# A change to a kernel

A Trainium2 kernel in raw Bass. Each change is traced through the code before it is run; then its result is given, and at the end why.

## The inputs

From the reference program:

~~~python
D_MODEL = 2048
BATCH = 1
SEQ = 256
DEPTH = 2
DEC_BATCH = 8
DEC_SEQ = 8
PAST_LEN = 2048
PAGE_SIZE = 128
N_META = 16
N_EVEN = (DEPTH + 1) // 2
N_ODD = DEPTH // 2
D_A = D_MODEL // 2
H_A = 8
BS_A = D_A // H_A
CONV_A = 4
C_RG = 8.0
D_B = D_MODEL // 2
H_B = 8
DK_B = D_B // H_B
DV_B = D_B // H_B
CHUNK_B = 64
LB_FLOOR = 1e-30
D_C = D_MODEL // 2
GROUP_C = 16
G_C = D_C // GROUP_C
P_C = 64
D_FF = ((8 * D_MODEL // 3 + 127) // 128) * 128
CONV_F = 3
EPS = 1e-6
EVEN_SPLITS = (D_A, D_A, D_B, D_B, D_B, D_B)
EVEN_SPLIT_IDX = tuple(int(v) for v in np.cumsum(EVEN_SPLITS)[:-1])
kernel_name = "hybrid_rglru_hgrn2_s5_convffn_step"
F32 = jnp.float32
~~~

The reference program's inputs, by name, type and shape:

~~~text
x_prompt: float32 [1, 256, 2048]
x_sample: float32 [8, 8, 2048]
state_a_conv: float32 [1, 8, 3, 1024]
state_a_h: float32 [1, 8, 1024]
state_b_S: float32 [1, 8, 8, 128, 128]
state_c_re: float32 [1, 8, 64, 64]
state_c_im: float32 [1, 8, 64, 64]
state_ffn_conv: float32 [2, 8, 2, 5504]
meta_tokens: float32 [16, 2048]
g_mix: float32 [2, 2048]
w_in_e: float32 [1, 2048, 6144]
conv_a_w: float32 [1, 4, 1024]
conv_a_b: float32 [1, 1024]
w_ra: float32 [1, 8, 128, 128]
b_ra: float32 [1, 8, 128]
w_ia: float32 [1, 8, 128, 128]
b_ia: float32 [1, 8, 128]
lam_a: float32 [1, 1024]
lb_logits: float32 [1, 1024]
gn_b: float32 [1, 1024]
w_out_e: float32 [1, 2048, 2048]
w_in_c: float32 [1, 2048, 1024]
lam_re: float32 [1, 64, 64]
lam_im: float32 [1, 64, 64]
log_dt: float32 [1, 64]
bmat_re: float32 [1, 64, 64, 16]
bmat_im: float32 [1, 64, 64, 16]
cmat_re: float32 [1, 64, 16, 64]
cmat_im: float32 [1, 64, 16, 64]
d_skip: float32 [1, 1024]
w_glu_v: float32 [1, 1024, 2048]
w_glu_g: float32 [1, 1024, 2048]
g_ffn: float32 [2, 2048]
w_up: float32 [2, 2048, 5504]
w_gate: float32 [2, 2048, 5504]
conv_f_w: float32 [2, 3, 5504]
conv_f_b: float32 [2, 5504]
w_down: float32 [2, 5504, 2048]
g_final: float32 [2048]
~~~

## The kernel

This version passes the check below. Parts that the changes do not touch are left out, as marked.

~~~python
import numpy as np
import concourse.bass as bass
from concourse import mybir
from contextlib import ExitStack
F32 = mybir.dt.float32
F32R = mybir.dt.float32r
U32 = mybir.dt.uint32
ALU = mybir.AluOpType
ACT = mybir.ActivationFunctionType
ds = bass.ds
P = 128
D = 2048
DC = D // P
META, SEQ = 16, 256
TP = META + SEQ
NS, LS = 8, 8
# ... lines 17 to 27 left out
G5, C5, P5 = 64, 16, 64
PAIRS = G5 // 2
CH = 16
STEP = 4
BLK = 1 + CH + NS
XW = STEP * BLK
QUARTER = PAIRS // 4
DEAD = META - 2
PCH = TP // CH
# ... lines 37 to 46 left out
BANK_CREDIT = 3
# ... lines 48 to 64 left out
    def then(self, ins):
        ins.then_inc(self.sem, 1)
        self.k += 1
        if self.i is None:
            self.eng.wait_ge(self.sem, self.base + self.k)
        else:
            self.eng.wait_ge(self.sem, self.i * self.per + (self.base + self.k))
# ... lines 72 to 87 left out
class Phase:
# ... lines 89 to 95 left out
    def group(self, i, r):
        return i * self.groups + (self.group0 + r)
    def bank(self, r):
        return r % self.banks
def plan():
# ... lines 101 to 104 left out
    rows += ffn(0) + [("win", 4, 4, 2, 2), ("glu", 8, 4, 4, 4)] + ffn(1)
# ... lines 106 to 125 left out
def build(nc, a, o):
    PH, _ = plan()
    ctx = ExitStack()
    with ctx:
# ... lines 130 to 143 left out
        sq = sb("sq", [P, T])
# ... lines 145 to 157 left out
        def union(at, *items):
            out = []
            for name, shape in items:
                t, at = place(name, shape, at)
                out.append(t)
            return out
        xin, rows = union(at_u, ("xin", [P, 3, D]), ("rows", [P, 9, P]))
        (XA, CT, IG, AA, HH, GA, Q, FZ, V, GB, SB, K, FM, QF, W, OB, TK, TV, TVM, WR, SS, SR, FE, FT, AV, AL, EM, M4, SEL, OT, QS) = union(
            at_u, ("XA", [P, 363]), ("CT", [P, 363]), ("IG", [P, T]), ("AA", [P, T]), ("HH", [P, T]), ("GA", [P, T]),
            ("Q", [P, T]), ("FZ", [P, T]), ("V", [P, T]), ("GB", [P, T]), ("SB", [P, T]), ("K", [P, 3 * P]),
            ("FM", [P, T]), ("QF", [P, T]), ("W", [P, T]), ("OB", [P, T]), ("TK", [P, 3, P]), ("TV", [P, 3, P]),
            ("TVM", [P, NS // 2, P]), ("WR", [P, 2, P]), ("SS", [P, NS, P]), ("SR", [P, P]), ("FE", [P, NS]),
            ("FT", [P, 368]), ("AV", [P, 2, AVW]), ("AL", [P, T - 2 * P]), ("EM", [P, 339]), ("M4", [P, NS // 2]), ("SEL", [P, 8 * LS]), ("OT", [P, P]),
            ("QS", [P, 2 * P]))
        slot_bytes = 2 * T * 4
        AT01 = AV[:, :, 0:P]
        AX = AV[:, 0, P:2 * P]
        ENDS = (AV[:, 0, 2 * P:2 * P + CH], AV[:, 1, P:P + CH])
        QS_PAST = (QS[:, 0:160].rearrange("p (q x) -> p q x", x=40)[:, :, 0:LS], QS[:, 152:248].rearrange("p (q x) -> p q x", x=24)[:, :, 0:LS])
        sqj, tsq, tss, DG = union(0, ("sqj", [P, 3, 4, D // 4]), ("tsq", [P, 3, 4]), ("tss", [P, 4]), ("DG", [P, 3, P]))
        XC, RT = union(14 * slot_bytes, ("XC", [P, T]), ("RT", [P, T]))
        UPW = 2 + TP + NS * (2 + LS)
        UP, CV, GT, AC, SF, NCF, srow, orow = union(
            at_u, ("UP", [P, UPW]), ("CV", [P, UPW]), ("GT", [P, T]), ("AC", [P, T]),
            ("SF", [P, NS * 2, FFC]), ("NCF", [P, 1 + NS, 2, FFC]), ("srow", [P, 6, P]), ("orow", [P, 7, P]))
        BT, BX, st5 = union(0, ("BT", [P, 8, STEP, 2, P]), ("BX", [P, 2, 8, P]), ("st5", [P, NS, 2, PAIRS]))
        cq, = union(14 * slot_bytes, ("cq", [P, PAIRS, C5]))
        cp, = union(at_u + 11424, ("cp", [P, PAIRS, C5]))
        m0, m1 = union(0, ("m0", [P, 2, 2 * QUARTER * BLK]), ("m1", [P, 2, 2 * QUARTER * BLK]))
        SCt, g0, g1 = union(8 * slot_bytes, ("SCt", [P, 2, PAIRS, PCH]), ("g0", [P, 2, 3, 4, PAIRS]), ("g1", [P, 2, 3, 4, PAIRS]))
        ys5, = union(8 * slot_bytes + 4352, ("ys5", [P, YS_RING, T]))
        CT3 = BX.rearrange("p r j n -> p (r j) n").rearrange("p (j r) n -> p j r n", r=2)
        xs, CT4, SC, fin5 = union(at_h, ("xs", [P, 2, PAIRS, XW]), ("CT4", [P, 8, 2, P]), ("SC", [P, PCH, 2, PAIRS]),
                                  ("fin5", [P, 1 + NS, 2, PAIRS]))
        io5o, = union(4 * 16 * P * STEP, ("io5o", [2 * PAIRS, 9, P]))
        U5, K5 = union(at_u, ("U5", [P, 8, STEP * XW]), ("K5", [P, STEP, 8, 2 * C5]))
        sp5, = union(at_u, ("sp5", [P, SPREAD_RING, 2, QUARTER, 4, CH]))
        sq5, = union(at_u + 4 * 8 * STEP * XW, ("sq5", [P, 2, QUARTER, 3, CH]))
        bp, bq = union(at_u + 4 * 8 * STEP * XW, ("bp", [P, PAIRS, C5]), ("bq", [P, PAIRS, C5]))
        A64 = ncva.rearrange("p s r c -> p (s r c)")[:, 0:3 * PAIRS].rearrange("p (k q) -> p k q", k=3)
        at_f = at_u + 18080
        CT1, CT2, C0, B2, AP5, eye5 = union(
# ... lines 200 to 205 stand in the diff
                                ("Bn", [P, 2, PAIRS, C5]))
        CX, = union(at_f, ("CX", [P, 2, 8, P]))
        CTs5 = (CT1, CT2, CT3, CT4)
        GS, VT = union(at_u, ("GS", [P, T]), ("VT", [P, T]))
        yo, GF, XL, S2, s2 = union(at_h, ("yo", [P, 3, D]), ("GF", [P, 2 * P]), ("XL", [P, 2 * P]), ("S2", [P, 2 * P]), ("s2", [P, 1]))
        yg, sql, rs3 = union(at_u, ("yg", [P, 2, T]), ("sql", [P, T]), ("rs3", [P, 3]))
        wide = [ctx.enter_context(nc.psum_tensor(f"banks{4 * i}", [P, 4, 512], F32)) for i in range(2)]
        bank = [wide[i // 4][:, i % 4, :] for i in range(8)]
        BA = (bank[3], bank[4])
        BM = (bank[5], bank[6])
        BO = bank[7]
        XB = (*bank[1:5], bank[6], bank[0])
        RB = (bank[5], bank[3], bank[4], bank[6])
        TB = bank[4:8]
        landed = [sem(f"landed{s}") for s in range(RING)]
        rounded = sem("rounded")
        split = sem("split")
        used = sem("used")
        evac = sem("evac")
        h_hi, h_lo = sem("h_hi"), sem("h_lo")
        act_hi, act_lo = sem("act_hi"), sem("act_lo")
        ssq_added = sem("ssq_added")
        ms_done = sem("ms_done")
        ms_inv = sem("ms_inv")
        rstd = sem("rstd")
        dchain, pchain = sem("dchain"), sem("pchain")
        consts_in, gains_in, rows_in = sem("consts_in"), sem("gains_in"), sem("rows_in")
        x_in = [sem(f"x_in{g}") for g in range(4)]
        rows_t, rows_c = sem("rows_t"), sem("rows_c")
        x_t, tok_sq, diag_made = sem("x_t"), sem("tok_sq"), sem("diag_made")
        once = sem("once")
        lam_v, lam_a = sem("lam_v"), sem("lam_a")
        out_dma = sem("out_dma")
        sg, sk, gated = sem("sg"), sem("sk"), sem("gated")
        lv_ready, lv_done, lv_taken = sem("lv_ready"), sem("lv_done"), sem("lv_taken")
        ks_end, tvm, masks_made, qs_zero = sem("ks_end"), sem("tvm"), sem("masks_made"), sem("qs_zero")
        conv_in, ct, xc, gates, gates_read = sem("conv_in"), sem("ct"), sem("xc"), sem("gates"), sem("gates_read")
        aa, th, t_in, mu, b_ready, ga, oa = sem("aa"), sem("th"), sem("t_in"), sem("mu"), sem("b_ready"), sem("ga"), sem("oa")
        kt, tk_copied = sem("kt"), sem("tk_copied")
        vt, tv_copied, sr_copied = sem("vt"), sem("tv_copied"), sem("sr_copied")
        past_read, past_copied_out, past_q = sem("past_read"), sem("past_copied_out"), sem("past_q")
        u_ready, s_done, inter = sem("u_ready"), sem("s_done"), sem("inter")
# ... lines 248 to 252 left out
        in5, a5v, a5a, t5, x5, x5a, x5v, st_in = (sem(n) for n in ("in5", "a5v", "a5a", "t5", "x5", "x5a", "x5v", "st_in"))
# ... lines 254 to 311 left out
        PIECES = [(t, slice(64 if t == 2 else 0, P), slice(c, c + D // 2)) for t in (0, 1, 2) for c in (0, D // 2)]
        NORMS = {"head": 0, "up00": 1, "win": 2, "up10": 3, "final": 4}
        def by_block(t):
            prompt = t[:, 0:TP].rearrange("p (c i e) -> p e i c", i=CH // STEP, e=STEP)
            return prompt[:, :, 1:4, :], prompt[:, :, 0, :], t[:, TP:T].rearrange("p (s b e) -> p e b s", b=LS // STEP, e=STEP)
        def blocked(t):
            steps = t.rearrange("p (e x) -> p e x", e=STEP)
            late = steps[:, :, 0:3 * BLK].rearrange("p e (i x) -> p e i x", x=BLK)
            return (late[:, :, :, 0:PCH], steps[:, :, 3 * BLK:3 * BLK + PCH],
                    steps[:, :, BLK:3 * BLK].rearrange("p e (b x) -> p e b x", x=BLK)[:, :, :, PCH:BLK])
        def diagonal(t, g):
            return t.rearrange("p a b (q g c) -> p (a b) q g c", q=4, g=2)[g * P5:(g + 1) * P5, :, :, g, :]
        def power(k, plane):
            return AP5[:, plane, k, :].unsqueeze(2).to_broadcast([P, PAIRS, C5])
        def times_power(eng, st, src, k, r, first, second, planes, j0=0, j1=8):
            q = slice(4 * j0, 4 * j1)
            eng.tensor_tensor(first, src[:, r, q], power(k, 1)[:, q], ALU.mult)
            st.then(eng.tensor_tensor(second, src[:, 1 - r, q], power(k, planes[r])[:, q], ALU.mult))
        def into_blocks(eng, first, second, plane):
            for g in range(2):
                rowsl = slice(g * P5, (g + 1) * P5)
                to = plane.rearrange("p j (q g c) -> p j q g c", q=4, g=2)[rowsl, :, :, g, :]
                view = lambda t: t[rowsl].rearrange("p (j q) c -> p j q c", q=4)
                ins = eng.tensor_tensor(to, view(first), view(second), ALU.add)
            return ins
        OF_B, OF_C = (0, 2), (2, 0)
        def take_x(copy, j):
            src = wide[(j + 1) % 2]
            dst = xs[:, :, 4 * j:4 * j + 4, :].rearrange("p r q x -> p q r x")
            x = src[:, :, 0:2 * XW].rearrange("p q (r x) -> p q r x", r=2)
            copy(dst[:, :, :, BLK:BLK + PCH], x[:, :, :, 0:PCH])
            copy(dst[:, :, :, 2 * BLK:XW], x[:, :, :, BLK:3 * BLK])
            return copy(dst[:, :, :, 0:BLK], x[:, :, :, 3 * BLK:XW])
        @block.sync
        def _(e):
# ... lines 347 to 354 left out
            ph = ph_head = PH["head"]
# ... lines 356 to 368 left out
            for t in range(8):
                load(PH["wout"], t // 4, t % 4, a["w_out_e"][0], 8 * (t // 4), 8, t % 4 * P)
            with e.Fori(2, 8) as i:
                for j in range(4):
                    load(PH["wout"], i, j, a["w_out_e"][0], 8 * (j % 2), 8, i * (2 * P) + (j // 2) * P)
            def ffn(l):
                for p, (f0, n) in enumerate(PARTS):
                    with e.Fori(0, n) as i:
                        for j in range(4):
                            load(PH[f"up{l}{p}"], i, j, a["w_up" if j < 2 else "w_gate"][l], 8 * (j % 2), 8, i * P + f0 * P)
                    with e.Fori(0, 8) as i:
                        for j in range(4):
                            k0, kn = halves(n)[j // 2]
                            load(PH[f"down{l}{p}"], i, j, a["w_down"][l], f0 + k0, kn, i * (2 * P) + j % 2 * P)
            ffn(0)
            with e.Fori(0, 4) as i:
                for j in range(4):
                    load(PH["win"], i, j, a["w_in_c"][0], 8 * (j % 2), 8, i * (2 * P) + (j // 2) * P)
            with e.Fori(0, 8) as i:
                for j in range(4):
                    load(PH["glu"], i, j, a["w_glu_v" if j % 2 == 0 else "w_glu_g"][0], 0, 8, i * (2 * P) + (j // 2) * P)
            ffn(1)
            yp, ys = o["y_prompt"][0], o["y_sample"].rearrange("s t d -> (s t) d")
            e.wait_ge(used, PH["up12"].tile(PH["up12"].bodies - 1, 3) + 1 + CREDIT)
            e.dma_start(GF[64:P, :], a["g_final"][D - 2 * P:D].partition_broadcast(64)).then_inc(gf_in, 16)
            for done, n, k in ((by_dve, 1, 0), (by_act, 1, 2), (by_dve, 2, 1), (by_dve, 3, 3), (by_dve, 4, 4), (by_act, 2, 5)):
                t, rowsl, cols = PIECES[k]
                e.wait_ge(done, n)
                e.dma_start(ys[:, cols] if t == 2 else yp[t * P:(t + 1) * P, cols], yo[rowsl, t, cols]).then_inc(out_dma, 16)
        @block.scalar
        def _(e):
            sc = nc.scalar
            def round_tile(ph, i, j):
                e.wait_ge(landed[j % RING], (ph.slot_use(i, j) + 1) * 16)
                e.wait_ge(used, ph.tile(i, j) + 1 + RING)
                sc.activation(wh[:, j % RING, :], raw[:, j % RING, :], ACT.Copy).then_inc(rounded, 1)
            def hi_of_x(ph, i, r, g, c):
                e.wait_ge(evac, ph.group(i, r) + 1 + BANK_CREDIT)
                sc.activation(part(h, c, 0), one(X, c), ACT.Copy, scale=prm[:, ds(c + g, 1)]).then_inc(h_hi, 1)
# ... lines 408 to 415 left out
            def row_columns(q):
# ... lines 417 to 419 left out
                sc.activation(prm[:, c0:c0 + w], RB[q % 4][:, 0:w], ACT.Copy).then_inc(rows_c, 1)
            def round_first(j):
                e.wait_ge(landed[j], 16)
                sc.activation(wh[:, j, :], raw[:, j, :], ACT.Copy).then_inc(rounded, 1)
            row_columns(0)
            e.wait_ge(rows_c, 1)
            for g in range(4):
                for c in range(4 * g, 4 * g + 4):
                    e.wait_ge(x_t, c + 1)
                    sc.activation(h[:, c, 0, :], XB[c % 6][:, 0:T], ACT.Copy, scale=col("g_mix", c)).then_inc(h_hi, 1)
# ... lines 430 to 446 left out
            ph = ph_head = PH["head"]
            def head(i, ended):
                n = i + 1
                for j in range(12):
# ... lines 451 to 455 left out
                    if j == 1:
                        e.wait_ge(evac, ph.group(i, 0) + 1 + BANK_CREDIT)
# ... lines 458 to 463 left out
                    if j == 8:
# ... lines 465 to 467 left out
                        for r in range(2):
                            c0 = TP + r * 4 * LS
                            ins = sc.activation(QS_PAST[r], QF[:, c0:c0 + 4 * LS].rearrange("p (q w) -> p q w", q=4), ACT.Copy)
                        ins.then_inc(past_q, 1)
                        e.wait_ge(vt, n)
                        sc.activation(TV[:, 0:2, :], BO[:, 0:256].rearrange("p (a n) -> p a n", a=2), ACT.Copy)
                        sc.activation(TV[0:80, 2, :], BO[0:80, 256:384], ACT.Copy).then_inc(tv_copied, 1)
                    if j == 9:
                        e.wait_ge(evac, ph.group(i, 4) + 1 + BANK_CREDIT)
# ... lines 477 to 484 left out
                    if j == 11:
# ... lines 486 to 488 left out
                        sc.activation(OT[:], BO[:, 0:P], ACT.Copy).then_inc(past_copied_out, 1)
            def keys_taken(i):
                e.wait_ge(kt, i + 1)
                sc.activation(TK[:, 0:2, :], BM[0][:, 0:256].rearrange("p (a n) -> p a n", a=2), ACT.Copy)
                sc.activation(TK[0:80, 2, :], BM[0][0:80, 256:384], ACT.Copy).then_inc(tk_copied, 1)
            def gate_made(i):
                e.wait_ge(evac, ph_head.group(i, 5) + 1 + BANK_CREDIT)
# ... lines 496 to 501 left out
            def output_taken(i):
                e.wait_ge(inter, i + 2)
                sc.activation(OB[:], BO[:, 0:T], ACT.Copy)
                sc.activation(W[:], BO[:, 0:T], ACT.Square).then_inc(oo, 1)
            def end_of(i, j):
# ... lines 507 to 510 left out
                if j == 1:
                    e.wait_ge(u_ready, i * 3 + 3)
                    e.wait_ge(s_out, i * 32 + 16)
                    sc.activation(SR[:], BA[0][:, 0:P], ACT.Copy).then_inc(sr_copied, 1)
                if j == 2:
                    e.wait_ge(oa, n)
                    sc.activation(part(act, i * 2, 0), HH[:], ACT.Copy).then_inc(act_hi, 1)
# ... lines 518 to 520 left out
                if j == 6:
                    e.wait_ge(ob, n)
                    sc.activation(part(act, i * 2 + 1, 0), OB[:], ACT.Copy).then_inc(act_hi, 1)
# ... lines 524 to 528 left out
            first = PH["wout"]
# ... lines 530 to 542 left out
            ph = PH["wout"]
# ... lines 544 to 552 left out
            def past_copied(l, qs):
                for q in qs:
                    w = min(P, 688 - q * P)
                    e.wait_ge(sf_t, l * 6 + q + 1)
                    sc.activation(SF.rearrange("p a f -> p (a f)")[:, q * P:q * P + w], TB[q % 4][:, 0:w], ACT.Copy).then_inc(sf_c, 1)
            def last_copied(l, qs):
                for q in qs:
                    w = min(P, 774 - q * P)
                    e.wait_ge(nc_t, 3 + l * 7 + q + 1)
                    sc.activation(orow[0:w, q, :], TB[q % 4][0:w, 0:P], ACT.Copy).then_inc(nc_c, 1)
            with e.Fori(2, 4) as i:
                wout(i)
            for q in range(3):
                w = (P, 216 - P, 72)[q]
                e.wait_ge(nc_t, q + 1)
                sc.activation(orow[0:w, q, :], TB[q][0:w, 0:P], ACT.Copy).then_inc(nc_c, 1)
# ... lines 569 to 579 left out
            def to_tokens(ph, i, j):
                r = j % 2
                if j >= 2:
                    e.wait_ge(evac, ph.group(i, r) + 1 + BANK_CREDIT)
                    e.wait_ge(y_t, i * 2 + (r + 1))
                    sc.activation(yg[:, r, :], one(X, i * 2 + r), ACT.Copy, scale=prm[:, ds(i * 2 + (COL["g_final"] + r), 1)]).then_inc(yg_done, 1)
                elif not (isinstance(i, int) and i == 0):
                    e.wait_ge(y_t, i * 2 + (r + 1))
                    sc.activation(yo[:, :, ds(i * (2 * P) + (r - 2) * P, P)], bank[2 + r][:, 0:3 * P].rearrange("p (t n) -> p t n", t=3), ACT.Copy) \
                        .then_inc(y_c, 1)
            def ffn(l, gnext):
                for p, (f0, n) in enumerate(PARTS):
                    ph = PH[f"up{l}{p}"]
                    cc = l * FFC + f0
                    def up(i, first=False):
                        for j in range(4):
# ... lines 596 to 606 left out
                            if j == 3:
                                e.wait_ge(prod, i + (cc + 1))
                                sc.activation(part(act, i, 0), AC[:], ACT.Copy).then_inc(act_hi, 1)
# ... lines 610 to 613 left out
                    ph = PH[f"down{l}{p}"]
# ... lines 615 to 645 left out
            def poles(b, j):
# ... lines 647 to 653 left out
                    e.wait_ge(a5v, 3)
                    sc.activation(r5[:, 10, :], r5[:, 9, :], ACT.Sin)
                    sc.activation(r5[:, 11, :], r5[:, 9, :], ACT.Sin, scale=0.5).then_inc(a5a, 1)
                if (b, j) == (4, 0):
                    e.wait_ge(t5, 2)
                    for r in range(2):
                        for hb in range(2):
                            for g in range(2):
                                rowsl = slice(g * P5, (g + 1) * P5)
                                src = bank[3 + 2 * r + hb][rowsl].rearrange("p (q g c) -> p q g c", g=2, c=C5)[:, :, g, :]
                                sc.activation(C0[rowsl, r, 16 * hb:16 * hb + 16, :], src, ACT.Copy)
                    e.wait_ge(t5, 3)
                    sc.activation(st5.rearrange("p s r k -> p (s r k)"), bank[2], ACT.Copy).then_inc(c0_made, 1)
            def store_last(l):
                store_rows(orow, conv_row_parts(774, 86), o["p_f_conv"][l].rearrange("s r (c p) -> (s r c) p", p=P),
                           o["s_f_conv"][l].rearrange("s r (c p) -> (s r c) p", p=P))
            ffn(0, COL["g_mix"] + DC)
            ph = PH["win"]
            for i in range(4):
                for j in range(4):
                    if (i, j) == (3, 2):
                        e.wait_ge(k_made, 1)
                        e.wait_ge(c4_made, 1)
                        for g in range(2):
                            ins = sc.activation(K5.rearrange("p k j n -> p (k j) n")[:, :, g * C5:(g + 1) * C5],
                                                bank[2].rearrange("p (m c) -> p m c", c=C5), ACT.Copy, scale=masks[:, g:g + 1])
                        ins.then_inc(k_spread, 1)
                    round_tile(ph, i, j)
                    if i == 0 and j == 1:
                        norm_root(NORMS["win"])
                    if (i, j) in BX_COPIED:
                        k = BX_COPIED.index((i, j))
                        for b in range(4):
                            r, hb = b // 2, b % 2
                            e.wait_ge(bt_t, 4 * k + b + 1)
                            sc.activation(BT[:, 4 * hb:4 * hb + 4, k, r, :], bank[3 + b].rearrange("p (j n) -> p j n", j=4),
                                          ACT.Copy).then_inc(bt_c, 1)
            for j in range(8):
                e.wait_ge(x5, j + 1)
                take_x(lambda to, x: sc.activation(to, x, ACT.Copy), j).then_inc(x5a, 1)
            e.wait_ge(ct4_zero, 1)
            for g in range(2):
# ... lines 696 to 702 stand in the diff
            e.wait_ge(quarters, 1)
            sc.activation(SCt[:, :, :, 0:PCH:4], SC[:, 0:PCH:4].rearrange("p c r q -> p r q c"), ACT.Copy).then_inc(fourth, 1)
            sc.activation(fin5[:, 0], SC[:, PCH - 1], ACT.Copy).then_inc(fin_made, 1)
            e.wait_ge(kconv, 1)
            e.wait_ge(carried, 1)
            e.wait_ge(fourth, 1)
            def ends(u):
                q = slice(u * QUARTER, (u + 1) * QUARTER)
                sc.activation(sp5[:, u % SPREAD_RING, :, :, 3, :], SCt[:, :, q, 0:CH], ACT.Copy).then_inc(ends5, 1)
            for u in range(SPREAD_RING):
                ends(u)
            for k in range(8):
                e.wait_ge(y_made, k + 1)
                if k >= YS_RING:
                    e.wait_ge(act_lo, 16 + FFC + k - YS_RING + 1)
                ys = ys5[:, k % YS_RING]
                for to, x in zip(by_block(ys), blocked(bank[(4 + k) % 8][:, 0:STEP * XW])):
                    order = "p e i c -> p c i e" if len(to.shape) == 4 else "p e c -> p c e"
                    ins = sc.activation(to.rearrange(order), x.rearrange(order), ACT.Gelu_apprx_tanh)
                ins.then_inc(y5g, 1)
                e.wait_ge(y5g, k + 1)
                sc.activation(act[:, k, 0, :], ys, ACT.Copy).then_inc(act_hi, 1)
                if k == 1:
                    ends(3)
            ph = PH["glu"]
            def glu(i):
                for j in range(4):
                    if j % 2:
                        e.wait_ge(used, ph.tile(i, j) + 1 + CREDIT)
                        sc.activation(GS[:], bank[j][:, 0:T], ACT.Sigmoid).then_inc(gsig, 1)
                    round_tile(ph, i, j)
                    if j % 2:
                        hi_of_x(ph, i, j, COL["g_ffn"] + DC, i * 2 + j // 2)
            with e.Fori(0, 4) as i:
                glu(i)
            for b, (s0, n) in enumerate(((0, 4), (4, 4), (8, 1))):
                e.wait_ge(fs_t, b + 1)
                sc.activation(io5o[:, s0:s0 + n, :].rearrange("p s n -> p (s n)"), TB[b][0:2 * PAIRS, 0:n * P], ACT.Copy).then_inc(fs_c, 1)
            e.wait_ge(fs_c, 3)
            for r, (np_, ns_) in enumerate((("p_c_re", "s_c_re"), ("p_c_im", "s_c_im"))):
                e.dma_start(o[np_][0, 0].rearrange("(q g) p -> q (g p)", g=2), io5o[32 * r:32 * r + 32, 0, :]).then_inc(out_dma, 16)
                e.dma_start(o[ns_][0].rearrange("s (q g) p -> q s (g p)", g=2), io5o[32 * r:32 * r + 32, 1:9, :]).then_inc(out_dma, 16)
            glu(4)
            past_copied(1, range(0, 4))
            glu(5)
            past_copied(1, range(4, 6))
            with e.Fori(6, 8) as i:
                glu(i)
            e.wait_ge(out_dma, 16 * (STORES_A + STORES_F + STORES_C))
            ffn(1, None)
            ph = PH["down12"]
            for j in range(2):
                to_tokens(ph, 7, j)
            for r in range(2):
                e.wait_ge(evac, ph.group(7, r) + 1 + BANK_CREDIT)
                e.wait_ge(y_t, DC - 1 + r)
                sc.activation(yg[:, r, 0:TP], X[:, DC - 2 + r, 0:TP], ACT.Copy, scale=col("g_final", DC - 2 + r)).then_inc(yg_done, 1)
                if r == 0:
                    sc.activation(rs[:, 0:1], ones[:, 0:1], ACT.Sqrt)
            for r in range(2):
                e.wait_ge(y_t, DC + 1 + r)
                sc.activation(yo[:, 0:2, (DC - 2 + r) * P:(DC - 1 + r) * P], bank[2 + r][:, 0:2 * P].rearrange("p (t n) -> p t n", t=2), ACT.Copy) \
# ... lines 765 to 769 left out
            def scaled(k):
                t, rowsl, cols = PIECES[k]
                sc.activation(yo[rowsl, t, cols], yo[rowsl, t, cols], ACT.Copy, scale=rs3[rowsl, t:t + 1]).then_inc(by_act, 1)
# ... lines 773 to 781 left out
        def _(e):
            gp = nc.gpsimd
            st = Steps(e, pchain)
            def square(xc):
                st.then(gp.tensor_tensor(sq[:], xc, xc, ALU.mult))
                gp.tensor_tensor(ssq[:], ssq[:], sq[:], ALU.add).then_inc(ssq_added, 1)
            e.wait_ge(once, 1)
            e.wait_ge(rows_t, 9)
            with e.Fori(0, HEADS) as i:
# ... lines 791 to 798 left out
                e.wait_ge(evac, PH["head"].group(i, 1) + 1 + BANK_CREDIT)
                e.wait_ge(inter, i + 1)
                gp.tensor_tensor(QF[:], Q[:], FM[:], ALU.mult).then_inc(lv_ready, 1)
                for s in range(1, NLV - 1):
# ... lines 803 to 811 left out
                    if s == 6:
                        e.wait_ge(s_done, i * NS + NS)
                        e.wait_ge(s_out, i * 32 + 16)
                        f = decays(8)[:, 2 * PCH:2 * PCH + NS]
# ... lines 816 to 819 left out
                gp.tensor_tensor(K[:, 0:TP - CH], K[:, 0:TP - CH], decays(CH)[:, PCH - 1:PCH].to_broadcast([P, TP - CH]), ALU.mult)                     .then_inc(ks_end, 1)
# ... lines 821 to 829 left out
            def squares(ph, groups, norm):
                e.wait_ge(ms_done, norm)
                st.then(gp.memset(ssq[:], 0.0))
                bodies = ph.bodies - (norm == 4)
                with e.Fori(0, bodies) as i:
                    st.enter(i, 2)
                    for r in range(2):
                        e.wait_ge(evac, ph.group(i, groups[r]) + 1 + BANK_CREDIT)
# ... lines 838 to 840 left out
                if norm == 4:
                    e.wait_ge(evac, ph.group(bodies, groups[0]) + 1 + BANK_CREDIT)
                    e.wait_ge(ssq_added, norm * DC - 2)
                    st.then(gp.tensor_tensor(sq[:, 0:TP], X[:, DC - 2, 0:TP], X[:, DC - 2, 0:TP], ALU.mult))
                    gp.tensor_tensor(ssq[:, 0:TP], ssq[:, 0:TP], sq[:, 0:TP], ALU.add).then_inc(ssq_added, 1)
# ... lines 846 to 853 left out
            squares(PH["wout"], (0, 1), 1)
            e.wait_ge(ms_done, 2)
# ... lines 856 to 859 left out
                e.dma_start(Bn[:, r], a[n][0].rearrange("(q g) p c -> (g p) q c", g=2)).then_inc(in5, 16)
            for r, n in enumerate(("cmat_re", "cmat_im")):
                e.dma_start(CN[:, r], a[n][0].rearrange("(j g) c p -> (g c) j p", g=8)).then_inc(in5, 16)
            for r, n in enumerate(("state_c_re", "state_c_im")):
                e.dma_start(io5[32 * r:32 * r + 32], a[n][0].rearrange("s (q g) p -> q s (g p)", g=2)).then_inc(in5, 16)
            e.wait_ge(a_made, 1)
            def pole_product(to, a, b):
                gp.tensor_tensor(tw5[:, 0], a[0], b[0], ALU.mult)
                st.then(gp.tensor_tensor(tw5[:, 1], a[1], b[1], ALU.mult))
                st.then(gp.tensor_tensor(to[0], tw5[:, 0], tw5[:, 1], ALU.subtract))
                gp.tensor_tensor(tw5[:, 0], a[0], b[1], ALU.mult)
                st.then(gp.tensor_tensor(tw5[:, 1], a[1], b[0], ALU.mult))
                st.then(gp.tensor_tensor(to[1], tw5[:, 0], tw5[:, 1], ALU.add))
            at = lambda n: (AP5[:, 1, n], AP5[:, 2, n])
            for n, (a5, b5) in enumerate(((0, 0), (1, 0), (1, 1), (3, 3), (4, 3), (4, 4), (6, 6), (7, 6))):
                pole_product(at(n + 1), at(a5), at(b5))
            pole_product((A64[:, 1], A64[:, 2]), at(7), at(7))
            st.then(gp.tensor_scalar(AP5[:, 0], AP5[:, 2], -1.0, None, ALU.mult))
            st.then(gp.tensor_scalar(A64[:, 0], A64[:, 2], -1.0, None, ALU.mult))
            gp.tensor_copy(tw5[:, 0], AP5[:, 1, 0]).then_inc(ap_made, 1)
            e.wait_ge(ap_made, 1)
            e.wait_ge(c0_made, 1)
            for n, to in ((1, CT1), (2, CT2)):
                st.then(gp.memset(to[:], 0.0))
                for r in range(2):
                    times_power(gp, st, C0, n - 1, r, cp[:], cq[:], OF_C)
                    st.then(into_blocks(gp, cp, cq, to[:, :, r, :]))
            squares(PH["down02"], (0, 1), 2)
            e.wait_ge(evac, PH["win"].group(0, 0) + BANK_CREDIT)
            e.wait_ge(out_dma, 16 * (STORES_A + STORES_F))
            gp.memset(U5[:], 0.0).then_inc(u5_zero, 1)
            gp.tensor_tensor(skip5[:], eye5[:].unsqueeze(1).to_broadcast([P, 8, C5]),
                             prm[:, COL["d_skip"]:COL["d_skip"] + 8].unsqueeze(2).to_broadcast([P, 8, C5]), ALU.mult).then_inc(skip_made, 1)
            st.then(gp.memset(BX[:], 0.0))
            for g in range(2):
                rowsl = slice(g * P5, (g + 1) * P5)
                ins = gp.tensor_copy(diagonal(BX, g), B2[rowsl].rearrange("p r (j q) c -> p (r j) q c", q=4))
            ins.then_inc(bx_made, 1)
            e.wait_ge(bx_made, 1)
            ip, iq = (BT[:, :, STEP - 1, r, 0:4 * C5].rearrange("p j (q c) -> p j q c", q=4) for r in range(2))
            for k in range(1, STEP):
                times_power(gp, st, B2, k - 1, 0, bp[:], bq[:], OF_B)
# ... lines 902 to 907 stand in the diff
                    rowsl = slice(g * P5, (g + 1) * P5)
                    to = BX[:, 1].rearrange("p j (q g c) -> p j q g c", q=4, g=2)[rowsl, :, :, g, :]
# ... lines 910 to 931 stand in the diff
            squares(PH["glu"], (1, 3), 3)
            squares(PH["down12"], (0, 1), 4)
        @block.vector
        def _(e):
            v = nc.vector
            st = Steps(e, dchain)
            def split_tile(ph, i, j):
                e.wait_ge(rounded, ph.tile(i, j) + 1 + RING)
                v.tensor_tensor(wl[:, j % RING, :], raw[:, j % RING, :], wh[:, j % RING, :].bitcast(F32), ALU.subtract) \
                    .then_inc(split, 1)
            def multiplied(ph, i, j):
                e.wait_ge(used, ph.tile(i, j) + 1 + CREDIT)
            def lo_of_x(c, g, hn):
                e.wait_ge(h_hi, hn)
                hi = part(h, c, 0).bitcast(F32)
                v.scalar_tensor_tensor(out=part(h, c, 1), in0=one(X, c), scalar=prm[:, ds(c + g, 1)], in1=hi,
                                       op0=ALU.mult, op1=ALU.subtract).then_inc(h_lo, 1)
            def norm_inverse(n):
                e.wait_ge(ms_done, n + 1)
                st.then(v.tensor_scalar(rs[:], BO[:, 0:T], 1.0 / D, EPS, ALU.mult, ALU.add))
                v.reciprocal(rs[:], rs[:]).then_inc(ms_inv, 1)
                e.wait_ge(rstd, n + 1)
            v.memset(tiny[:, 11, 0:1], 0.0).then_inc(split, CREDIT)
            v.memset(tiny[:, 11, 1:2], 0.0).then_inc(used, CREDIT)
            v.memset(tiny[:, 11, 2:3], 0.0).then_inc(evac, BANK_CREDIT)
            v.memset(tiny[:, 11, 3:4], 0.0).then_inc(inter, 1)
            v.memset(tiny[:, 11, 4:5], 0.0).then_inc(s_done, NS)
            v.memset(tiny[:, 11, 5:6], 0.0).then_inc(s_out, 16)
            v.memset(tiny[:, 11, 6:7], 0.0).then_inc(y_t, 2)
            v.memset(tiny[:, 11, 7:8], 0.0).then_inc(y_c, 2)
            v.memset(ones[:], 1.0)
            v.memset(AV[:], 0.0)
            v.memset(AL[:], 0.0)
            v.memset(QS[:], 0.0).then_inc(qs_zero, 1)
            e.wait_ge(consts_in, 16)
            for w in EM_AT:
                n = P // (2 * w)
                at = EM_AT[w]
                st.then(v.tensor_reduce(EM[:, at:at + n], halves_of(ident[:], w, 0), mybir.AxisListType.X, ALU.add))
                v.tensor_copy(EM[:, at + n:at + 2 * n], EM[:, at:at + n])
                if w <= 8:
                    n3 = 40 // w if w < 8 else 1
# ... lines 974 to 1029 left out
            ph = ph_head = PH["head"]
            def take(i, dst, r):
                multiplied(ph, i, 2 * r + 1)
                v.tensor_tensor(dst, bank[ph.bank(r)][:, 0:T], rs[:], ALU.mult).then_inc(evac, 1)
                e.wait_ge(evac, ph.group(i, r) + 1 + BANK_CREDIT)
            def head(i, ended):
# ... lines 1036 to 1065 left out
                for j in range(12):
# ... lines 1067 to 1087 left out
                    if j == 7:
# ... lines 1089 to 1091 left out
                        v.tensor_tensor(XAs[:, :, 3:3 + LS], samples(pv), samples(rs), ALU.mult).then_inc(evac, 1)
# ... lines 1093 to 1160 left out
            def add_to_x(ph, i, r, j, b=None):
                c = i * 2 + r
                multiplied(ph, i, j)
                v.tensor_tensor(one(X, c), one(X, c), bank[ph.bank(r) if b is None else b][:, 0:T], ALU.add).then_inc(evac, 1)
# ... lines 1165 to 1167 left out
            first = PH["wout"]
# ... lines 1169 to 1180 left out
            ph = PH["wout"]
# ... lines 1182 to 1189 left out
            def poles(b, j):
# ... lines 1191 to 1232 left out
                if (b, j) == (2, 3):
                    e.wait_ge(t5, 1)
                    az = bank[2][:, 0:4 * PAIRS].rearrange("p (k n) -> p k n", k=4)
                    v.tensor_copy(AP5[:, 1, 0, :], az[:, 0, :])
                    v.tensor_copy(AP5[:, 2, 0, :], az[:, 1, :]).then_inc(a_made, 1)
                    zb = lambda k: az[:, 2 + k, :].unsqueeze(2).to_broadcast([P, PAIRS, C5])
# ... lines 1239 to 1250 left out
            def ffn(l, gnext, norm_next):
                for p, (f0, n) in enumerate(PARTS):
                    ph = PH[f"up{l}{p}"]
# ... lines 1254 to 1256 left out
                    def up(i, first=False):
                        for j in range(4):
# ... lines 1259 to 1266 left out
                            if j == 1:
# ... lines 1268 to 1270 left out
                                v.tensor_tensor(UPs[:, :, 2:2 + LS], samples(pv), samples(rs), ALU.mult).then_inc(evac, 1)
# ... lines 1272 to 1281 left out
                            if j == 3:
                                multiplied(ph, i, 3)
                                v.tensor_tensor(GT[:], bank[1][:, 0:T], rs[:], ALU.mult).then_inc(evac, 1)
                                e.wait_ge(evac, ph.group(i, 1) + 1 + BANK_CREDIT)
# ... lines 1286 to 1298 left out
                    ph = PH[f"down{l}{p}"]
# ... lines 1300 to 1318 left out
                    if end:
                        for r in range(2):
                            multiplied(ph, ph.bodies - 1, 2 + r)
                            v.tensor_tensor(X[:, DC - 2 + r, META:TP], X[:, DC - 2 + r, META:TP], bank[ph.bank(r)][:, META:TP], ALU.add) \
                                .then_inc(evac, 1)
            ffn(0, COL["g_mix"] + DC, 2)
            ph = PH["win"]
            for i in range(ph.bodies):
                for j in range(4):
                    if (i, j) == (3, 2):
                        e.wait_ge(bx_used, STEP)
                        e.wait_ge(skip_made, 1)
                        first = bank[2][:, 0:8 * C5].rearrange("p (j c) -> p j c", c=C5)
# ... lines 1332 to 1337 left out
                    if j % 2:
# ... lines 1339 to 1342 left out
                        ins.then_inc(evac, 1)
            split_tile(ph, 3, 3)
            e.wait_ge(st_in, 1)
# ... lines 1346 to 1349 left out
            def scan_pairs(u0, u1):
# ... lines 1351 to 1353 left out
                for i in range(1, 4):
                    n = PCH if i == 1 else PCH + NS
                    prev, cur = (xs[:, :, q, BLK * k:BLK * k + n] for k in (i - 1, i))
# ... lines 1357 to 1362 left out
                    else:
                        v.tensor_tensor(SC[:, :, :, q].rearrange("p c r q -> p r q c"), cur[:, :, :, 0:PCH], m(m0)[:, :, :, 0:PCH], ALU.add)
                        v.tensor_tensor(cur[:, :, :, PCH:n], cur[:, :, :, PCH:n], m(m0)[:, :, :, PCH:n], ALU.add).then_inc(scan5, u1 - u0)
# ... lines 1366 to 1370 left out
            group = SC[:, 1:PCH].rearrange("p (g m) r q -> p r g m q", m=4)
            four = [P, 2, 4, PAIRS]
            for m in range(1, 4):
                complex_step(g0[:, :, 0], g1[:, :, 0], AP5[:, 1:2, 6, :].unsqueeze(2).to_broadcast(four),
                             AP5[:, 0::2, 6, :].unsqueeze(2).to_broadcast(four), group[:, :, :, m - 1, :])
                st.then(v.tensor_tensor(group[:, :, :, m, :], group[:, :, :, m, :], g0[:, :, 0], ALU.add))
            for g in range(4):
                complex_step(g0[:, :, 0, 0], g1[:, :, 0, 0], A64[:, 1:2, :].to_broadcast([P, 2, PAIRS]), A64[:, 0::2, :], SC[:, 4 * g])
# ... lines 1379 to 1383 left out
            full = [P, 3, 4, PAIRS]
# ... lines 1385 to 1392 left out
            for r in range(2):
                ins = v.tensor_tensor(SCt[:, r, :, 1:PCH].rearrange("p q (g m) -> p m g q", m=4)[:, 0:3],
                                      SC[:, 1:PCH, r, :].rearrange("p (g m) q -> p m g q", m=4)[:, 0:3], g0[:, r], ALU.add)
# ... lines 1396 to 1423 left out
            ph = PH["glu"]
            with e.Fori(0, ph.bodies) as i:
                st.enter(i, 2)
                for j in range(4):
                    if j % 2:
# ... lines 1429 to 1431 left out
                        v.tensor_tensor(one(X, c), one(X, c), VT[:], ALU.add).then_inc(evac, 2)
# ... lines 1433 to 1437 left out
            e.wait_ge(evac, PH["down12"].group(7, 1) + 1 + BANK_CREDIT)
            v.tensor_tensor(sql[:, META:TP], X[:, DC - 1, META:TP], X[:, DC - 1, META:TP], ALU.mult).then_inc(sql_made, 1)
            def scaled(k):
                t, rowsl, cols = PIECES[k]
                v.tensor_scalar(yo[rowsl, t, cols], yo[rowsl, t, cols], rs3[rowsl, t:t + 1], None, ALU.mult).then_inc(by_dve, 1)
# ... lines 1443 to 1462 left out
        def _(e):
# ... lines 1464 to 1478 left out
            def free(ph, i, r):
                e.wait_ge(evac, ph.group(i, r) + (1 + BANK_CREDIT - ph.banks))
# ... lines 1481 to 1484 left out
            def mean_squares(n):
                e.wait_ge(ssq_added, n * DC)
                pe.matmul(BO[:, 0:T], ones[:], ssq[:], start=True, stop=True).then_inc(ms_done, 1)
            def token_mean_squares():
# ... lines 1489 to 1492 left out
                ins.then_inc(ms_done, 1)
# ... lines 1494 to 1508 left out
            ph = ph_head = PH["head"]
            def level(i, s):
                h, out = LEVELS[s], BA[s % 2]
                if s == 0:
                    e.wait_ge(evac, ph_head.group(i, 1) + 1 + BANK_CREDIT)
# ... lines 1514 to 1538 left out
            def head(i, ended):
                n = i + 1
                for j in range(12):
# ... lines 1542 to 1566 left out
                    if j == 7:
                        if ended:
                            e.wait_ge(oinv, i)
                        e.wait_ge(evac, ph.group(i, 2) + 1 + BANK_CREDIT)
# ... lines 1571 to 1644 left out
            ph = PH["wout"]
            e.wait_ge(evac, ph.group(0, 0) + BANK_CREDIT - 2)
            early(ph, 0, keys_turned)
            e.wait_ge(evac, ph.group(0, 0) + BANK_CREDIT - 1)
# ... lines 1649 to 1652 left out
            e.wait_ge(evac, ph.group(0, 0) + BANK_CREDIT)
# ... lines 1654 to 1693 left out
            def poles(b, j):
                if (b, j) == (2, 1):
                    e.wait_ge(a5v, 4)
                    for k, r in enumerate((12, 13, 8, 9)):
                        ins = pe.transpose(bank[2][:, k * PAIRS:(k + 1) * PAIRS], r5[:, r, :], ident[0:PAIRS, 0:PAIRS])
# ... lines 1699 to 1710 left out
            def tables(k):
# ... lines 1712 to 1718 left out
                for j in range(8):
                    for r in range(2):
                        for q in range(4):
                            ins = pe.matmul(bank[2][32 * q:32 * q + 32, (8 * k + j) * C5:(8 * k + j + 1) * C5],
                                            BX[:, r, j, 32 * q:32 * q + 32], C0[:, r, 4 * j + q, :], start=r == 0, stop=r == 1)
# ... lines 1724 to 1765 left out
            def ffn(l):
                split_h = DC * (2 if l == 0 else 4)
                for p, (f0, n) in enumerate(PARTS):
                    ph = PH[f"up{l}{p}"]
                    def up(i, first=False):
                        for j in range(4):
                            if l == 1 and first and j == 0:
                                e.wait_ge(evac, ph.group(0, 0) + BANK_CREDIT - 2)
# ... lines 1774 to 1786 left out
                    ph = PH[f"down{l}{p}"]
# ... lines 1788 to 1819 left out
            ph = PH["win"]
# ... lines 1821 to 1835 left out
            e.wait_ge(evac, PH["glu"].group(0, 0) + BANK_CREDIT - 2)
            e.wait_ge(bt_c, 4 * STEP)
            for j in range(8):
                if j == 1:
                    e.wait_ge(k_spread, 1)
                    e.wait_ge(evac, PH["glu"].group(0, 0) + BANK_CREDIT)
                if j >= 2:
                    e.wait_ge(x5a, j - 1)
                for r in range(2):
                    for t in range(STEP):
                        for q in range(4):
                            ins = pe.matmul(wide[(j + 1) % 2][:, q, r * XW:(r + 1) * XW], BT[32 * q:32 * q + 32, j, STEP - 1 - t, r, :],
                                            U5[32 * q:32 * q + 32, j, t * XW:(t + 1) * XW], start=t == 0, stop=t == STEP - 1)
# ... lines 1849 to 1851 left out
            for j in range(8):
                for t in range(STEP):
                    for q in range(4):
                        ins = pe.matmul(YB(j)[32 * q:32 * q + 32, t * XW:STEP * XW], K5[32 * q:32 * q + 32, t, j, :],
                                        U5[32 * q:32 * q + 32, j, 0:(STEP - t) * XW], start=t == 0, stop=False)
# ... lines 1857 to 1861 left out
            for k in range(8):
                if k % 2 == 0:
                    e.wait_ge(scan5, k // 2 + 1)
                for t in range(STEP):
                    for r in range(2):
                        for q in range(4):
                            read_out(k, t, r, q, YB(k)[32 * q:32 * q + 32, t * XW:t * XW + 3 * BLK], xs[:, r, 4 * k + q, 0:3 * BLK], False)
            for k in range(8):
# ... lines 1870 to 1872 left out
                for t in range(STEP):
                    for r in range(2):
                        for q in range(4):
                            out = YB(k)[32 * q:32 * q + 32, t * XW:(t + 1) * XW].rearrange("p (i x) -> p i x", x=BLK)[:, :, 1:PCH]
                            ins = read_out(k, t, r, q, out, sp5[:, k // 2 % SPREAD_RING, r, 4 * (k % 2) + q],
                                           t == STEP - 1 and r == 1)
                ins.then_inc(y_made, 1)
            e.wait_ge(act_lo, 16 + FFC + 5)
            ph = PH["glu"]
# ... lines 1882 to 1885 left out
            def glu(i, first=False):
# ... lines 1887 to 1889 left out
            glu(0, True)
            with e.Fori(1, 4) as i:
                glu(i)
            e.wait_ge(fin_made, 1)
            for s in range(9):
                ins = pe.transpose(TB[s // 4][0:2 * PAIRS, s % 4 * P:s % 4 * P + P], fin5[:, s].rearrange("p r q -> p (r q)"), ident[:])
                if s % 4 == 3 or s == 8:
                    ins.then_inc(fs_t, 1)
            glu(4)
# ... lines 1899 to 1901 left out
            glu(5)
            past_turned(1, range(4, 6))
            with e.Fori(6, 8) as i:
                glu(i)
# ... lines 1906 to 1914 left out
def kernel(**inputs):
# ... lines 1916 to 1919 left out
    odd = (rows // C5 % 2).astype(np.float32)
# ... lines 1921 to 1929 left out
~~~

## The check

Each version is built for the chip and then run in the instruction-level simulator with its race detector on. The run must end, and the outputs must be finite and agree with the reference within bounds. A version can fail by a data race, a semaphore race, a deadlock, NaN or inf, wrong values, a read of memory that it has not written, or a refusal by the build. The simulator fills memory that was never written with NaN and refuses most reads of bytes that still belong to an earlier tile.

## Change 1, to the kernel above

~~~diff
--- before.py
+++ after.py
@@ -200,6 +200,7 @@
             at_f, ("CT1", [P, 8, 2, P]), ("CT2", [P, 8, 2, P]), ("C0", [P, 2, PAIRS, C5]), ("B2", [P, 2, PAIRS, C5]),
             ("AP5", [P, 3, len(POWERS), PAIRS]), ("eye5", [P, C5]))
         C4, = union(at_f + 4 * (16 * P * 2 + 2 * PAIRS * C5), ("C4", [P, 2, PAIRS, C5]))
+        C4re, = union(4 * (16 * P * STEP + 16 * P), ("C4re", [P, PAIRS, C5]))
         skip5, = union(at_u + 4 * (8 * STEP * XW + STEP * 8 * 2 * C5), ("skip5", [P, 8, C5]))
         tw5, = union(at_u + 11424, ("tw5", [P, 2, PAIRS]))
         r5, CN, io5, Bn = union(at_f, ("r5", [PAIRS, 16, P]), ("CN", [P, 2, 8, P5]), ("io5", [2 * PAIRS, NS, P]),
@@ -696,7 +697,7 @@
                 rowsl = slice(g * P5, (g + 1) * P5)
                 for r in range(2):
                     ins = sc.activation(CT4[rowsl, :, r, :].rearrange("p j (q g c) -> p j q g c", q=4, g=2)[:, :, :, g, :],
-                                        C4[rowsl, r].rearrange("p (j q) c -> p j q c", q=4), ACT.Copy)
+                                        (C4re if r == 0 else C4[:, 1])[rowsl].rearrange("p (j q) c -> p j q c", q=4), ACT.Copy)
             ins.then_inc(ct4_made, 1)
             e.wait_ge(scan5, 4)
             sc.activation(fin5[:, 1:1 + NS].rearrange("p s r q -> p r q s"), xs[:, :, :, XW - NS:XW], ACT.Copy)
@@ -902,6 +903,13 @@
                 gp.tensor_tensor(ip, B2[:, 1].rearrange("p (j q) c -> p j q c", q=4), power(k - 1, 1).rearrange("p (j q) c -> p j q c", q=4), ALU.mult)
                 st.then(gp.tensor_tensor(iq, B2[:, 0].rearrange("p (j q) c -> p j q c", q=4),
                                          power(k - 1, 2).rearrange("p (j q) c -> p j q c", q=4), ALU.mult))
+                if k == 2:
+                    e.wait_ge(ms_done, 3)
+                    for j0 in (0, 4):
+                        part4 = C4re[:, 4 * j0:4 * j0 + 16]
+                        second = sq[:, 0:16 * C5].rearrange("p (q c) -> p q c", c=C5)
+                        times_power(gp, st, C0, 3, 0, part4, second, OF_C, j0, j0 + 4)
+                        st.then(gp.tensor_tensor(part4, part4, second, ALU.add))
                 e.wait_ge(bx_used, k)
                 into_blocks(gp, bp, bq, BX[:, 0])
                 for g in range(2):
@@ -910,22 +918,19 @@
                     ins = gp.tensor_tensor(to, ip[rowsl], iq[rowsl], ALU.add)
                 ins.then_inc(bx_made, 1)
                 e.wait_ge(bx_made, k + 1)
-            for r in range(2):
-                times_power(gp, st, C0, 3, r, C4[:, r], bq[:], OF_C)
-                st.then(gp.tensor_tensor(C4[:, r], C4[:, r], bq[:], ALU.add))
+            times_power(gp, st, C0, 3, 1, C4[:, 1], bq[:], OF_C)
+            st.then(gp.tensor_tensor(C4[:, 1], C4[:, 1], bq[:], ALU.add))
             gp.memset(sq[:, 0:1], 0.0).then_inc(c4_made, 1)
             e.wait_ge(c4_made, 1)
             e.wait_ge(bx_used, STEP)
-            e.wait_ge(ms_done, 3)
             for j0 in (0, 4):
                 first, second = (t[:, 0:16 * C5].rearrange("p (q c) -> p q c", c=C5) for t in (sq, ssq))
                 for r in range(2):
                     times_power(gp, st, C0, 2, r, first, second, OF_C, j0, j0 + 4)
                     st.then(into_blocks(gp, first, second, CT3[:, j0:j0 + 4, r, :]))
-                if j0 == 0:
-                    e.wait_ge(evac, PH["glu"].group(0, 0) + BANK_CREDIT)
-                    gp.tensor_copy(xs[:, :, :, BLK + PCH:2 * BLK], st5.rearrange("p s r q -> p r q s")).then_inc(st_in, 1)
             gp.memset(sq[:, 0:1], 0.0).then_inc(ct_made, 1)
+            e.wait_ge(evac, PH["glu"].group(0, 0) + BANK_CREDIT)
+            gp.tensor_copy(xs[:, :, :, BLK + PCH:2 * BLK], st5.rearrange("p s r q -> p r q s")).then_inc(st_in, 1)
             gp.memset(CT4[:], 0.0).then_inc(ct4_zero, 1)
             e.wait_ge(y_made, 8)
             load_past(1)
~~~

### Trace

1. Hunks in order.
- Allocation: a new name `C4re`, `[P, PAIRS, C5]`, at offset `4 * (16 * P * STEP + 16 * P)`.
- Scalar: the CT4 fill takes real rows from `C4re` instead of `C4[:, 0]`.
- Pool, table loop: at `k == 2`, a wait for `ms_done` 3, then two half passes that write `C4re` with `sq` as scratch.
- Pool, after the loop: only `C4[:, 1]` is made, the later `ms_done` wait goes, and the `st5` copy with its `evac` wait moves from inside the CT3 loop to after `ct_made`.

2. Where `C4re` lies. P = 128 and STEP = 4, so the offset is 4 * (8192 + 2048) = 40960 bytes. Its size is 32 * 16 * 4 = 2048 bytes per partition, so it spans 40960 to 43008. The offsets are bytes: `io5o` at `4*16*P*STEP` = 32768 follows the same convention, and `slot_bytes = 2 * T * 4`.

3. What else lies there? The line `BT, BX, st5 = union(0, ...)` places three names in sequence. BT is 8 * 4 * 2 * 128 * 4 = 32768 bytes, ending at 32768. BX is 2 * 8 * 128 * 4 = 8192 bytes, ending at 40960. `st5`, `[P, NS, 2, PAIRS]`, is 8 * 2 * 32 * 4 = 2048 bytes, from 40960 to 43008. Both ends are already well aligned, so padding is not expected between them, although `place` itself is left out. `C4re` therefore covers exactly the bytes of `st5`. Whether that matters depends on the lifetime of `st5`.

4. Lifetime of `st5`. The writer is Scalar in `poles` at (4, 0): `sc.activation(st5.rearrange("p s r k -> p (s r k)"), bank[2], ACT.Copy).then_inc(c0_made, 1)`. Pool passes `e.wait_ge(c0_made, 1)` before making CT1 and CT2, long before the table loop. The printed reader is the Pool copy `gp.tensor_copy(xs[:, :, :, BLK + PCH:2 * BLK], st5...)`. No second writer of `st5` is printed. Its value must survive from `c0_made` until that copy.

5. Order on Pool after the change. Trip k = 1 makes BX. Trip k = 2 waits for `ms_done` 3 and runs j0 = 0 and j0 = 4, writing `C4re[:, 0:16]` and `C4re[:, 16:32]`, which is all 512 elements. Trip k = 3 follows, then `C4[:, 1]`, CT3, `ct_made`, and only then the `evac` wait and the `st5` copy. Every element of `st5` is replaced before the copy reads it. The old position of the copy, after the j0 = 0 half, would also have come after trip 2.

6. Could this show as a data race instead? The Scalar write of `st5` is ordered before the Pool writes by `c0_made`. The `C4re` writes are closed by `st.then`, which increments `pchain` and waits for it, so the later Pool copy reads landed data. Scalar reads `C4re` only after `ct4_zero`, which Pool raises after all of this. Nothing here is unordered; the bytes simply hold another quantity.

7. What the copy moves. `xs` columns BLK + PCH = 25 + 17 = 42 to 50 are the eight sample columns of block 1. They are meant to be the initial states of the eight samples. Vector waits for `st_in` and then scans; in `scan_pairs` at i = 2 the previous block is `xs[:, :, q, BLK:BLK + 25]`, which includes those columns. The samples would then start from C times the fourth pole power. Those values are finite. `fin5[:, 1:1 + NS]` is taken from the scanned `xs` and stored as `s_c_re` and `s_c_im`, and the sample outputs read `xs` as well.

8. Does the new wait close a cycle? At k = 2 Pool needs `ms_done` 3. `squares(PH["down02"], (0, 1), 2)` ran on Pool earlier, so its squares are already issued. Vector's `norm_inverse(2)` waits for the same value, and Scalar calls `norm_root(NORMS["win"])` at (0, 1) of the phase. The TensorE order of `mean_squares(2)` against `tables` is left out, so an inversion there cannot be ruled out from the printed lines, but nothing printed points to one.

9. Scratch and the removed wait. The new pass uses only `sq`; Pool's own squares wrote it last and `st.then` serialises it. The CT3 pass still uses `ssq` as scratch, and its `ms_done` 3 wait now sits earlier on the same sequencer, so it still precedes that use.

10. The split of C4. `C4` at `at_f + 4 * (4096 + 1024)` lies on `B2`: CT1 and CT2 take 4096 floats and C0 takes 1024. That explains a separate home for the real half while B2 is live. `times_power(..., 3, 0, part4, second, OF_C, 0, 4)` forms `C0[:, 0]` times plane 1 and `C0[:, 1]` times plane `OF_C[0]` = 0, with q = 0:16, matching the 16-row views. After the loop B2 is dead and `C4[:, 1]` is written before `c4_made`. Scalar reads `C4[:, 1]` and `C4re` only, so no unwritten half is read.

11. Moved copy. `CT4` is cleared after the `evac` wait, as `xs` is written after it; both lie at `at_h`. Scalar and Vector only wait later for `ct4_zero` and `st_in`, and Pool needs nothing from them in between beyond the end of the `win` groups. This closes.

12. Neighbours in memory. `cq` is at 37632 to 39680 and `io5o` ends at 37376; `g1` ends near 32000. `st5` is the only printed name found to collide.

13. Weighing. The overwrite in steps 3 to 5 happens on every schedule, in Pool's own order, with ordered and finite data. No tracking by name of raw addresses is printed that would refuse the read, so a refusal is a smaller possibility, and a cycle through the unseen TensorE order smaller still. The forecast is finite but wrong sample states and sample outputs.

Verdict before the run: it gives wrong values (chance of passing: 4 in 100).

### Result

The version read memory that it had not written, or went out of bounds.

~~~text
RuntimeError: Attempt to read data for sbuf tensor st5_100 (id: 71) accessed memory that's potentially conflicting with
  - C4re_127 (line 152, 
~~~

## Trying a fix

Steps 3 to 5 found it: the refused name st5_100 and the listed writer C4re_127 share bytes 40960 to 43008, and the moved copy reads them after `C4re` is written. The rest of the message is cut. C4[:, 0] is a free home once B2 is dead, in trip 3.

~~~diff
--- before.py
+++ after.py
@@ -201,5 +201,5 @@
             ("AP5", [P, 3, len(POWERS), PAIRS]), ("eye5", [P, C5]))
         C4, = union(at_f + 4 * (16 * P * 2 + 2 * PAIRS * C5), ("C4", [P, 2, PAIRS, C5]))
-        C4re, = union(4 * (16 * P * STEP + 16 * P), ("C4re", [P, PAIRS, C5]))
+        C4re = C4[:, 0]
         skip5, = union(at_u + 4 * (8 * STEP * XW + STEP * 8 * 2 * C5), ("skip5", [P, 8, C5]))
         tw5, = union(at_u + 11424, ("tw5", [P, 2, PAIRS]))
@@ -904,5 +904,5 @@
                 st.then(gp.tensor_tensor(iq, B2[:, 0].rearrange("p (j q) c -> p j q c", q=4),
                                          power(k - 1, 2).rearrange("p (j q) c -> p j q c", q=4), ALU.mult))
-                if k == 2:
+                if k == STEP - 1:
                     e.wait_ge(ms_done, 3)
                     for j0 in (0, 4):
~~~

st5 then keeps its bytes until the moved copy. In trip 3 the products into bp, bq, ip and iq are Pool's last reads of B2, and they come before the half passes; the later block writes read only those products. The real half stays in the loop with sq as scratch. The risks are a reader of B2 on another engine in a left-out line, which is unlikely, and the later ms_done wait, whose value was already reached in the failed run. Chance of passing: 88 in 100.

The patched version passed the check.

The run confirms that the refused read is gone and that the real half can be made over `B2` in trip 3; the patched version was not run on a chip. The patch cures the fault and adds no order. It gives up the separate home and the trip-2 placement, so one `bx_used` wait fewer follows the real half. The forecast guessed at left-out readers of `B2`, and its "already reached" assumes that the refused read was the moved copy, `st5`'s only printed reader. No other printed place needs mending.

## Why change 1 failed

The rule is the stated check: most reads of bytes that now belong to another name are refused, however well the accesses are ordered. Before the change no printed name was written over `st5` between its fill and its copy, and both halves of `C4` waited until the table loop had finished with `B2`. On a chip the samples would, by the code, start from a product of C and a pole power; that is not run.

The trace in hindsight. Step 13 went wrong, while steps 2 to 5 had the real cause with correct byte counts. It said "No tracking by name of raw addresses is printed that would refuse the read" and so forecast finite wrong values. The check's own wording shows such tracking: the simulator "refuses most reads of bytes that still belong to an earlier tile". The run stops at that read, before any output is compared. The effect on samples in step 7 is what a chip would give, not what this check meets first. Step 6 rightly found the accesses ordered; order does not satisfy the ownership check. Step 8 left open an order that it could not see; the patched version has the same `ms_done` wait one trip later, and passes. Step 10 misread a plane: `OF_B, OF_C = (0, 2), (2, 0)` makes `OF_C[0]` 2, not 0; the verdict does not rest on it.

To carry over. When a change places a new name at a hand-computed address, list every name whose bytes it covers and whether each is read again before those bytes are rewritten under that name. Most such reads are refused by this simulator as stale memory, even if all accesses are ordered and finite.
